# Split-precision f32r output projection for the memory cross-attention, with its weight and activation splits, ring slots and cross-engine hand-offs

A Trainium2 kernel in raw Bass, reviewed for correctness before it was run.

## The reference

~~~python
import jax, jax.numpy as jnp
from jax import lax
import numpy as np
D_MODEL = 1024
BATCH = 1
SEQ = 512
DEPTH = 1
GRID_W = 64
MEM_LEN = 256
HEAD_DIM = 64
NA_HEADS = 8
NA_WIDTH = NA_HEADS * HEAD_DIM
CONV_WIDTH = D_MODEL - NA_WIDTH
MIX_WIDTH = NA_WIDTH + CONV_WIDTH
CONV_K = 3
NA_WIN_ROWS = 8
NA_WIN_COLS = 16
MEM_HEADS = 4
MEM_HEAD_DIM = 128
MEM_WIDTH = MEM_HEADS * MEM_HEAD_DIM
N_EXPERTS = 16
EC_CAPACITY_FACTOR = 2
EXPERT_FF = 2048
LN_EPS = 1e-5
DN_ALPHA = (2 * DEPTH) ** 0.25
DN_BETA = (8 * DEPTH) ** -0.25
kernel_name = "hybrid_na2d_shortconv_memxattn_ecmoe"
def layer_norm(x, g, b):
    xf = x.astype(jnp.float32)
    mu = jnp.mean(xf, axis=-1, keepdims=True)
    var = jnp.mean(jnp.square(xf - mu), axis=-1, keepdims=True)
    return ((xf - mu) * lax.rsqrt(var + LN_EPS)).astype(x.dtype) * g + b
def window_starts(n, win):
    return jnp.clip(jnp.arange(n) - win // 2, 0, n - win)
def neighbourhood_attention(q, k, v, rpb):
    B, S, H, Dh = q.shape
    rows = S // GRID_W
    kr = min(NA_WIN_ROWS, rows)
    kc = NA_WIN_COLS
    qg = q.reshape(B, rows, GRID_W, H, Dh)
    kg = k.reshape(B, rows, GRID_W, H, Dh)
    vg = v.reshape(B, rows, GRID_W, H, Dh)
    row_idx = window_starts(rows, kr)[:, None] + jnp.arange(kr)[None, :]
    k_rows = kg[:, row_idx]
    v_rows = vg[:, row_idx]
    scores = jnp.einsum('brqhd,brjkhd->bhrqjk', qg, k_rows,
                        preferred_element_type=jnp.float32) * (Dh ** -0.5)
    dr_idx = row_idx - jnp.arange(rows)[:, None] + (NA_WIN_ROWS - 1)
    cols = jnp.arange(GRID_W)
    dc = cols[None, :] - cols[:, None]
    dc_idx = jnp.clip(dc, -(kc - 1), kc - 1) + (kc - 1)
    c_start = window_starts(GRID_W, kc)[:, None]
    col_mask = (cols[None, :] >= c_start) & (cols[None, :] < c_start + kc)
    bias = rpb[:, dr_idx[:, None, :, None], dc_idx[None, :, None, :]]
    scores = scores + bias[None].astype(jnp.float32)
    scores = jnp.where(col_mask[:, None, :], scores, jnp.finfo(jnp.float32).min)
    probs = jax.nn.softmax(scores.reshape(B, H, rows, GRID_W, kr * GRID_W), axis=-1)
    probs = probs.reshape(B, H, rows, GRID_W, kr, GRID_W).astype(v.dtype)
    out = jnp.einsum('bhrqjk,brjkhd->brqhd', probs, v_rows)
    return out.reshape(B, S, H * Dh)
def short_conv(u, w):
    rhs = w[:, None, :].astype(u.dtype)
    return lax.conv_general_dilated(u, rhs, window_strides=(1,),
                                    padding=[(CONV_K // 2, CONV_K // 2)],
                                    dimension_numbers=('NWC', 'WIO', 'NWC'),
                                    feature_group_count=u.shape[-1])
def hybrid_mixer(x, w_in, rpb, conv_w, w_out):
    B, S, _ = x.shape
    proj = x @ w_in
    splits = [NA_WIDTH, 2 * NA_WIDTH, 3 * NA_WIDTH,
              3 * NA_WIDTH + CONV_WIDTH, 3 * NA_WIDTH + 2 * CONV_WIDTH]
    q, k, v, b_gate, c_gate, h = jnp.split(proj, splits, axis=-1)
    heads = lambda t: t.reshape(B, S, NA_HEADS, HEAD_DIM)
    y_na = neighbourhood_attention(heads(q), heads(k), heads(v), rpb)
    y_conv = b_gate * short_conv(c_gate * h, conv_w)
    return jnp.concatenate([y_na, y_conv], axis=-1) @ w_out
def memory_cross_attention(x, mem, wq, wk, wv, wo):
    B, S, _ = x.shape
    M = mem.shape[1]
    q = (x @ wq).reshape(B, S, MEM_HEADS, MEM_HEAD_DIM)
    k = (mem @ wk).reshape(B, M, MEM_HEADS, MEM_HEAD_DIM)
    v = (mem @ wv).reshape(B, M, MEM_HEADS, MEM_HEAD_DIM)
    s = jnp.einsum('bshd,bmhd->bhsm', q, k,
                   preferred_element_type=jnp.float32) * (MEM_HEAD_DIM ** -0.5)
    p = jax.nn.softmax(s, axis=-1).astype(v.dtype)
    o = jnp.einsum('bhsm,bmhd->bshd', p, v).reshape(B, S, MEM_WIDTH)
    return o @ wo
def expert_choice_moe(x, w_router, w_gate, w_up, w_down):
    B, S, D = x.shape
    cap = EC_CAPACITY_FACTOR * S // N_EXPERTS
    logits = jnp.einsum('bsd,de->bse', x, w_router, preferred_element_type=jnp.float32)
    affinity = jax.nn.softmax(logits, axis=-1)
    gates, idx = lax.top_k(jnp.swapaxes(affinity, 1, 2), cap)
    xe = jax.vmap(lambda xb, ib: xb[ib])(x, idx)
    hid = jax.nn.silu(jnp.einsum('becd,edf->becf', xe, w_gate)) * \
        jnp.einsum('becd,edf->becf', xe, w_up)
    ye = jnp.einsum('becf,efd->becd', hid, w_down) * gates[..., None].astype(x.dtype)
    scatter = lambda ib, yb: jnp.zeros((S, D), yb.dtype).at[ib.reshape(-1)].add(yb.reshape(-1, D))
    return jax.vmap(scatter)(idx, ye)
def setup_inputs(seed: int = 0) -> dict:
    key = jax.random.key(seed)
    ks = jax.random.split(key, 20)
    nrm = lambda k, shape, scale: jax.random.normal(k, shape, jnp.float32) * scale
    L = DEPTH
    return {
        "x": nrm(ks[0], (BATCH, SEQ, D_MODEL), 1.0),
        "mem": nrm(ks[1], (BATCH, MEM_LEN, D_MODEL), 1.0),
        "w_in": nrm(ks[2], (L, D_MODEL, 3 * NA_WIDTH + 3 * CONV_WIDTH), D_MODEL ** -0.5),
        "na_rpb": nrm(ks[3], (L, NA_HEADS, 2 * NA_WIN_ROWS - 1, 2 * NA_WIN_COLS - 1), 0.1),
        "conv_w": nrm(ks[4], (L, CONV_K, CONV_WIDTH), CONV_K ** -0.5),
        "w_mix_out": nrm(ks[5], (L, MIX_WIDTH, D_MODEL), MIX_WIDTH ** -0.5 * DN_BETA),
        "ln1_g": 1.0 + nrm(ks[6], (L, D_MODEL), 0.02),
        "ln1_b": nrm(ks[7], (L, D_MODEL), 0.02),
        "w_mem_q": nrm(ks[8], (L, D_MODEL, MEM_WIDTH), D_MODEL ** -0.5),
        "w_mem_k": nrm(ks[9], (L, D_MODEL, MEM_WIDTH), D_MODEL ** -0.5),
        "w_mem_v": nrm(ks[10], (L, D_MODEL, MEM_WIDTH), D_MODEL ** -0.5),
        "w_mem_out": nrm(ks[11], (L, MEM_WIDTH, D_MODEL), MEM_WIDTH ** -0.5 * DN_BETA),
        "ln2_g": 1.0 + nrm(ks[12], (L, D_MODEL), 0.02),
        "ln2_b": nrm(ks[13], (L, D_MODEL), 0.02),
        "w_router": nrm(ks[14], (L, D_MODEL, N_EXPERTS), D_MODEL ** -0.5),
        "w_exp_gate": nrm(ks[15], (L, N_EXPERTS, D_MODEL, EXPERT_FF), D_MODEL ** -0.5),
        "w_exp_up": nrm(ks[16], (L, N_EXPERTS, D_MODEL, EXPERT_FF), D_MODEL ** -0.5),
        "w_exp_down": nrm(ks[17], (L, N_EXPERTS, EXPERT_FF, D_MODEL), EXPERT_FF ** -0.5 * DN_BETA),
        "ln3_g": 1.0 + nrm(ks[18], (L, D_MODEL), 0.02),
        "ln3_b": nrm(ks[19], (L, D_MODEL), 0.02),
    }
def reference(x, mem, w_in, na_rpb, conv_w, w_mix_out, ln1_g, ln1_b,
              w_mem_q, w_mem_k, w_mem_v, w_mem_out, ln2_g, ln2_b,
              w_router, w_exp_gate, w_exp_up, w_exp_down, ln3_g, ln3_b):
    for l in range(DEPTH):
        x = layer_norm(DN_ALPHA * x + hybrid_mixer(x, w_in[l], na_rpb[l], conv_w[l], w_mix_out[l]),
                       ln1_g[l], ln1_b[l])
        x = layer_norm(DN_ALPHA * x + memory_cross_attention(x, mem, w_mem_q[l], w_mem_k[l],
                                                             w_mem_v[l], w_mem_out[l]),
                       ln2_g[l], ln2_b[l])
        x = layer_norm(DN_ALPHA * x + expert_choice_moe(x, w_router[l], w_exp_gate[l],
                                                        w_exp_up[l], w_exp_down[l]),
                       ln3_g[l], ln3_b[l])
    return x
_drawn_inputs = setup_inputs
def setup_inputs(seed=0):
    import zlib
    import numpy as np
    out = dict(_drawn_inputs(seed))
    spreads = {}
    factors = {'na_rpb': 8.0,
     'ln1_b': 2.804,
     'ln3_g': 24.741,
     'ln3_b': 24.153,
     'ln2_g': 2.678,
     'ln2_b': 3.719}
    for name, (base, spread) in spreads.items():
        noise = np.random.default_rng([zlib.crc32(name.encode()), seed]).standard_normal(out[name].shape)
        drawn = base * np.exp(spread * noise) if base else spread * noise
        out[name] = __import__('jax').numpy.asarray(drawn.astype(out[name].dtype))
    for name, factor in factors.items():
        out[name] = (out[name] * factor).astype(out[name].dtype)
    return out
~~~

## The kernel before

This version passed the check below.

Parts that the change does not touch are left out, as marked.

~~~python
from contextlib import ExitStack
import concourse.bass as bass
import numpy as np
from concourse import mybir
F32 = mybir.dt.float32
F32R = mybir.dt.float32r
ALU = mybir.AluOpType
ACT = mybir.ActivationFunctionType
AX = mybir.AxisListType.X
P = 128
D, S, M = 1024, 512, 256
KT, TT, MT = D // P, S // P, M // P
GRID_W, ROWS = 64, S // 64
NAH, NAD = 8, 64
WIN_C = 16
RPB_R, RPB_C = 15, 31
CW = 512
MH = 4
E, CAP, FF = 16, 64, 2048
PAIRS = E // 2
ALPHA = float(2 ** 0.25)
EPS = 1e-5
FMIN = float(np.finfo(np.float32).min)
SLOT = 4096
SLOTS = 8
FIRST = 3
CPE = 12
CPP = 2 * CPE
RPB_N = NAH * RPB_R * RPB_C
RPB_PAD = 8
BSEG = 256
C_ID, C_TRI, C_ONE, C_RANK, C_MASK = 0, 128, 256, 384, 448
C_N = C_MASK + 3 * 2 * 16
# ... lines 34 to 43 left out
        col = 16 * g + i % 16
        start = np.clip(col - WIN_C // 2, 0, GRID_W - WIN_C)
        for a in range(2):
            key = cols[(g + a) % 4]
            ok = (key[None, :] >= start[:, None]) & (key[None, :] < start[:, None] + WIN_C)
            c[:, C_MASK + (2 * kind + a) * 16:][:, :16] = np.where(ok, 0, FMIN)
    return c
KIND = (0, 1, 1, 2)
BIAS_AT = ((8, 16), (0, 16), (0, 8))
PJ_MK, PJ_MV, PJ_C, PJ_H, PJ_B, PJ_OUT, PJ_MQ, PJ_MO = 12, 16, 18, 22, 26, 30, 38, 46
TN_MEM, TN_V, TN_NA, TN_X1, TN_MP, TN_X2, TN_AFF, TN_MASK = 0, 4, 8, 24, 32, 40, 48, 49
NU = 16
MU = 8
FILL = [[12, 13], [14, 15], [16], [17]] + [[n] for n in range(PJ_C, PJ_OUT)]
CH_MK, CH_MV, CH_OUT, CH_MQ, CH_MO, CHUNKS = 3, 4, 8, 10, 11, 12
PRE_SLOT = (0, 1, 7, 0, 1, 7, 0, 1, 7, 0, 3, 2)
PIECES = 24
PIECE_CHUNK = [c for c in (0, 1, 2, 5, 6, 7) for _ in range(4)]
PIECE_PJ = list(range(12)) + list(range(PJ_C, PJ_OUT))
OUT_K = (4, 6, 0, 2)
OUT_ORDER = [(k + 4) % KT for k in range(KT)]
POOL_GROUPS, DVE_GROUPS = (0, 1, 4, 5), (2, 3, 6, 7)
OUT_SLOT = ((1, 2), (4, 5))
MQ_GROUPS = 4
MIX = 3 + 8
def build(nc, x, mem, w_in, na_rpb, conv_w, w_mix_out, ln1_g, ln1_b, w_mem_q, w_mem_k, w_mem_v, w_mem_out,
          ln2_g, ln2_b, w_router, w_gate, w_up, w_down, ln3_g, ln3_b, consts, out):
    with ExitStack() as ctx:
        def sb(name, *shape):
            return ctx.enter_context(nc.sbuf_tensor(name, [P, *shape], F32))
        def sem(name):
            return ctx.enter_context(nc.semaphore(name))
        ring = sb("ring", SLOTS * SLOT)
        res = sb("res", TT, D)
        xT = sb("xT", KT, S)
        yt = sb("yt", SLOT)
        work = sb("work", 6 * 512)
        kv = sb("kv", 2048)
        ln = sb("ln", 2, D)
        cst = sb("cst", C_N)
        cw = sb("cw", 3, 4)
        wr = sb("wr", KT, E)
        stat = sb("stat", 96)
        def parts(name, tensor, at, *shape):
            return nc.alloc_sbuf_tensor_at(name, [P, *shape], F32R, offset=nc.lookup_mloc(tensor).addr + 4 * at)
        x_hi = parts("x_hi", xT, 0, KT, S)
        x_lo = parts("x_lo", ring, 3 * SLOT, KT, S)
        piece = parts("piece", ring, 2 * SLOT, 2, 2, KT, P)
        y_hi = parts("y_hi", yt, 0, KT, S)
        y_lo = parts("y_lo", ring, 6 * SLOT, KT, S)
        out_w = [[parts(f"out_w{n}{a}", ring, OUT_SLOT[n][a] * SLOT, 2, 4, 512) for a in range(2)] for n in range(2)]
        mq_w = [parts("mq_hi", ring, 7 * SLOT, KT, 512), parts("mq_lo", ring, 0, KT, 512)]
        na = ring[:, 4 * SLOT:]
        qz = na[:, 0:4096].rearrange("p (h t) -> p h t", h=NAH)
        kT = na[:, 4096:6144].rearrange("p (h t) -> p h t", h=4)
        vp = na[:, 6144:8192].rearrange("p (a n) -> p a n", a=4)
        memT = na[:, 8192:10240].rearrange("p (k m) -> p k m", k=KT)
        uT = na[:, 10240:12288].rearrange("p (m t) -> p m t", m=4)
        mem_tok = yt[:, 0:2048].rearrange("p (t d) -> p t d", t=MT)
        rpb_win = ln[:, :, :].rearrange("p a d -> p (a d)").rearrange("p (h n) -> p h n", h=NAH)
        taps_out = yt[:, 2048:4096].rearrange("p (m t) -> p m t", m=4)
        cq = yt[:, 0:2048].rearrange("p (h t) -> p h t", h=MH)
        oT = yt[:, 2048:4096].rearrange("p (h t) -> p h t", h=MH)
        sc = [work[:, 512 * b:512 * b + 512].rearrange("p (j n) -> p j n", j=2) for b in range(2)]
        pr = [work[:, 1024 + 512 * b:1536 + 512 * b].rearrange("p (j n) -> p j n", j=2) for b in range(2)]
        prT = [work[:, 2048 + 512 * b:2560 + 512 * b].rearrange("p (j n) -> p j n", j=4) for b in range(2)]
        kmT = kv[:, 0:1024].rearrange("p (h m) -> p h m", h=MH)
        vm = kv[:, 1024:2048].rearrange("p (a n) -> p a n", a=MT)
        ident = cst[:, C_ID:C_ID + P]
        y_acc = xT[:, :, :].rearrange("p k t -> p (k t)").rearrange("p (t d) -> p t d", t=TT)
        xeT = yt[:, 0:1024].rearrange("p (k n) -> p k n", k=KT)
        hidT = yt[:, 1024:1536].rearrange("p (s n) -> p s n", s=4)
        ye = yt[:, 1536:2560]
        scat = yt[:, 2560:3072].rearrange("p (t n) -> p t n", t=TT)
        pick = yt[:, 3072:3584].rearrange("p (t e n) -> p t e n", t=TT, e=2)
        pick_g = yt[:, 3584:4096].rearrange("p (t e n) -> p t e n", t=TT, e=2)
        silu = [work[:, 512 * b:512 * b + 512] for b in range(2)]
        hid = [work[:, 1024 + 512 * b:1536 + 512 * b] for b in range(2)]
# ... lines 122 to 140 left out
        bank = [ctx.enter_context(nc.psum_tensor(f"bank{n}", [P, 512], F32)) for n in range(8)]
        pj, ps, pt, pv = bank[0:2], bank[2:4], bank[4:6], bank[6:8]
        px = pt + pv
        rpb_pad = nc.dram_tensor("rpb_pad", [RPB_N + 2 * RPB_PAD], F32, kind="Internal").ap()
        x_in = [sem(f"x_in{t}") for t in range(TT)]
        q_in = [sem(f"q_in{m}") for m in range(4)]
        ident_in, mem_in, cst_in, small_in = (sem(n) for n in ("ident_in", "mem_in", "cst_in", "small_in"))
        half_set = sem("half_set")
        rpb_padded, rpb_in = sem("rpb_padded"), sem("rpb_in")
        ln_in = sem("ln_in")
        pre_in = {s: sem(f"pre_in{s}") for s in sorted(set(PRE_SLOT))}
        x_turned, x_hi_kept, x_lo_kept = (sem(n) for n in ("x_turned", "x_hi_kept", "x_lo_kept"))
        hi_split, lo_split = sem("hi_split"), sem("lo_split")
        out_hi, out_lo_pool, out_lo_dve = sem("out_hi"), sem("out_lo_pool"), sem("out_lo_dve")
        mq_hi_split, mq_lo_split = sem("mq_hi_split"), sem("mq_lo_split")
        att_hi, conv_gated, conv_hi, x1_hi = (sem(n) for n in ("att_hi", "conv_gated", "conv_hi", "x1_hi"))
        exp_in = [sem(f"exp_in{s}") for s in range(SLOTS)]
        exp_used = sem("exp_used")
        turned = sem("turned")
        turn_kept = [sem(f"turn_kept{b}") for b in range(2)]
        projected = sem("projected")
        proj_kept = [sem(f"proj_kept{b}") for b in range(2)]
        scored = sem("scored")
        scores_kept = [sem(f"scores_kept{b}") for b in range(2)]
        pv_done = sem("pv_done")
        att_kept = [sem(f"att_kept{b}") for b in range(2)]
        zeroed, maxed, exped, probs_ready = (sem(n) for n in ("zeroed", "maxed", "exped", "probs_ready"))
        var_ready, gained, rstd_ready, normed, scaled, shifted = (
            sem(n) for n in ("var_ready", "gained", "rstd_ready", "normed", "scaled", "shifted"))
        vec = sem("vec")
        logits_done, lmaxed, lexped, aff_ready, chosen_ready, ranked = (
# ... lines 172 to 179 left out
        pre_src = [cols512(win, 0), cols512(win, 1), cols512(win, 2), cols512(w_mem_k[0], 0), cols512(w_mem_v[0], 0),
                   cols512(win, 4), cols512(win, 5), cols512(win, 3), cols512(wmo, 0), cols512(wmo, 1),
                   cols512(w_mem_q[0], 0), w_mem_out[0].rearrange("(k p) n -> p k n", p=P)]
        def pre_chunk(c):
            s = ring[:, PRE_SLOT[c] * SLOT:(PRE_SLOT[c] + 1) * SLOT]
            return s.rearrange("p (k n) -> p k n", k=4 if c == CH_MO else KT)
        def chunk_in(eng, c):
            eng.wait_ge(pre_in[PRE_SLOT[c]], 16 * PRE_SLOT[1:c + 1].count(PRE_SLOT[c]))
        def out_group(g):
            n, k = g // 4, OUT_K[g % 4]
# ... lines 190 to 213 left out
        def _(sp):
            def load_pre(c):
                sp.dma_start(pre_chunk(c), pre_src[c]).then_inc(pre_in[PRE_SLOT[c]], 16)
            def load_exp(m, pair, j):
                sp.dma_start(exp_chunk(m), exp_src(pair, j)).then_inc(exp_in[(m + FIRST) % SLOTS], 16)
            sp.dma_start(cst[:, 0:C_TRI], consts[:, 0:C_TRI]).then_inc(ident_in, 16)
            for t in range(TT):
                sp.dma_start(res[:, t, :], x[0, P * t:P * t + P, :]).then_inc(x_in[t], 16)
            for m in range(4):
                sp.dma_start(raw_piece(m), pre_src[0][:, :, P * m:P * m + P]).then_inc(q_in[m], 16)
            load_pre(1)
            load_pre(2)
            sp.wait_ge(lo_split, 4)
            load_pre(CH_MK)
            sp.wait_ge(lo_split, 8)
            load_pre(CH_MV)
            sp.wait_ge(lo_split, 12)
            load_pre(5)
            sp.wait_ge(projected, PJ_MV)
            load_pre(6)
            sp.wait_ge(projected, PJ_C)
            load_pre(7)
            for c, done in ((CH_OUT, 16), (CH_OUT + 1, 20)):
                sp.wait_ge(lo_split, done)
                load_pre(c)
            sp.wait_ge(projected, PJ_OUT)
            load_pre(CH_MQ)
            sp.wait_ge(projected, PJ_MQ)
            load_pre(CH_MO)
            sp.wait_ge(mq_lo_split, MQ_GROUPS)
            for m in range(3):
                load_exp(m, 0, m)
            sp.wait_ge(projected, PJ_MO)
            for m in range(3, 7):
                load_exp(m, 0, m)
            sp.wait_ge(projected, PJ_MO + 8)
            load_exp(7, 0, 7)
            with sp.Fori(0, PAIRS - 1) as i:
                for j in range(CPP):
                    m = SLOTS + j
                    sp.wait_ge(exp_used, i * CPP + (j + 1))
                    load_exp(m, i + m // CPP, m % CPP)
            for j in range(CPP - SLOTS):
                sp.wait_ge(exp_used, (PAIRS - 1) * CPP + j + 1)
                load_exp(SLOTS + j, PAIRS - 1, SLOTS + j)
            for t in range(TT):
                if t < TT - 1:
                    sp.wait_ge(shifted, t + 1)
                else:
                    sp.wait_ge(normed, 2 * TT + 1)
                sp.dma_start(out[0, P * t:P * t + P, :], y_acc[:, t, :]).then_inc(stored, 16)
            sp.wait_ge(stored, 16 * TT)
        @block.gpsimd
        def _(pool):
            nc.gpsimd.memset(neg_half, -0.5).then_inc(half_set, 1)
            for p in range(PIECES):
                pool.wait_ge(hi_split, p + 1)
                nc.gpsimd.tensor_tensor(piece[:, p % 2, 1, :, :], raw_piece(p), piece[:, p % 2, 0, :, :].bitcast(F32),
                                        ALU.subtract).then_inc(lo_split, 1)
            pool.wait_ge(half_set, 1)
            def inverse_std(n):
                pool.wait_ge(var_ready, n + 1)
                nc.gpsimd.tensor_tensor(rstd(n % TT), var_eps, neg_half, ALU.pow).then_inc(rstd_ready, 1)
            def add_b(t):
                pool.wait_ge(scaled, t + 1)
                y = y_acc[:, t, :]
                nc.gpsimd.tensor_tensor(y, y, ln[:, 1, :], ALU.add).then_inc(shifted, 1)
            for i, g in enumerate(POOL_GROUPS):
                raw, hi, lo = out_group(g)
                pool.wait_ge(out_hi, g + 1)
                nc.gpsimd.tensor_tensor(lo, raw, hi.bitcast(F32), ALU.subtract).then_inc(out_lo_pool, 1)
            for n in range(3 * TT):
                inverse_std(n)
                for g in range(2 * n, min(2 * n + 2, MQ_GROUPS)):
                    k = slice(2 * g, 2 * g + 2)
                    pool.wait_ge(mq_hi_split, g + 1)
                    nc.gpsimd.tensor_tensor(mq_w[1][:, k, :], pre_chunk(CH_MQ)[:, k, :], mq_w[0][:, k, :].bitcast(F32),
                                            ALU.subtract).then_inc(mq_lo_split, 1)
                if n > 2 * TT:
                    add_b(n - 2 * TT - 1)
        @block.scalar
        def _(act):
            def load_ln(g, b):
                act.dma_start(ln[:, 0, :], g.to_broadcast([P, D])).then_inc(ln_in, 16)
                act.dma_start(ln[:, 1, :], b.to_broadcast([P, D])).then_inc(ln_in, 16)
            def load_small():
                act.dma_start(mem_tok, mem[0].rearrange("(t p) d -> p t d", p=P)).then_inc(mem_in, 16)
                act.dma_start(cst[:, C_TRI:], consts[:, C_TRI:]).then_inc(cst_in, 16)
                flat = na_rpb[0].rearrange("h r c -> (h r c)")
                act.dma_start(rpb_pad[RPB_PAD:RPB_PAD + RPB_N], flat).then_inc(rpb_padded, 16)
                act.dma_start(rpb_pad[0:RPB_PAD], flat[0:RPB_PAD]).then_inc(rpb_padded, 16)
                act.dma_start(rpb_pad[RPB_PAD + RPB_N:], flat[0:RPB_PAD]).then_inc(rpb_padded, 16)
                with nc.allow_non_contiguous_dma(reason="a few per-channel scalars"):
                    for k in range(3):
# ... lines 308 to 315 left out
            def split(p):
# ... lines 317 to 320 left out
                if p >= 2:
                    act.wait_ge(projected, PIECE_PJ[p - 2] + 1)
                nc.scalar.activation(piece[:, p % 2, 0, :, :], raw_piece(p), ACT.Copy).then_inc(hi_split, 1)
            def keep_turn(n, dst):
                act.wait_ge(turned, n + 1)
                nc.scalar.activation(dst, pt[n % 2][:, :].rearrange("p (a b) -> p a b", a=4), ACT.Copy)\
                    .then_inc(turn_kept[n % 2], 1)
            def keep_proj(n, dst, width=512):
                act.wait_ge(projected, n + 1)
                nc.scalar.activation(dst, pj[n % 2][:, 0:width], ACT.Copy).then_inc(proj_kept[n % 2], 1)
            for n in range(2 * TT):
                t, a = divmod(n, 2)
                act.wait_ge(x_turned, n + 1)
                nc.scalar.activation(x_hi[:, 4 * a:4 * a + 4, P * t:P * t + P],
                                     px[n % 4][:, :].rearrange("p (a b) -> p a b", a=4), ACT.Copy).then_inc(x_hi_kept, 1)
            split(0)
            split(1)
            load_small()
            for n in range(4):
                split(n + 2)
                if n == 0:
                    act.wait_ge(zeroed, 1)
                act.wait_ge(projected, n + 1)
                for j in range(2):
                    h = slice(64 * j, 64 * j + 64)
                    last = nc.scalar.activation(qz[h, 2 * n + j, :].rearrange("p (g r c) -> p g r c", g=4, r=ROWS),
                                                pj[n % 2][h, :].rearrange("p (r g c) -> p g r c", r=ROWS, g=4),
                                                ACT.Copy, scale=NAD ** -0.5)
                last.then_inc(proj_kept[n % 2], 1)
            load_bias()
            for n in range(4, 8):
# ... lines 352 to 355 left out
            for m in range(4):
                n = 8 + m
                if m < 2:
                    split(n + 2)
                act.wait_ge(projected, n + 1)
                src = pj[n % 2]
                nc.scalar.activation(uT[:, m, 0:P].rearrange("p (r g c) -> p r g c", r=ROWS, g=2),
                                     key_tokens(src[:, :], 0), ACT.Copy)
                nc.scalar.activation(uT[:, m, P:S].rearrange("p (a r x) -> p a r x", a=3, r=ROWS),
                                     src[:, :].rearrange("p (r c) -> p r c", r=ROWS)[:, :, 8:56]
                                     .rearrange("p r (a x) -> p a r x", a=3), ACT.Copy).then_inc(proj_kept[n % 2], 1)
            for m in range(4):
                keep_turn(TN_V + m, vp[:, :, P * m:P * m + P])
            def keep_att(hp):
                act.wait_ge(pv_done, 4 * hp + 4)
                nc.scalar.activation(y_hi[:, hp, :].rearrange("p (r g c) -> p g r c", r=ROWS, g=4),
                                     pv[hp % 2][:, :].rearrange("p (g r c) -> p g r c", g=4, r=ROWS), ACT.Copy)\
                    .then_inc(att_hi, 1)
            def split_out(g):
                raw, hi, _ = out_group(g)
                nc.scalar.activation(hi, raw, ACT.Copy).then_inc(out_hi, 1)
            for u in range(NU):
                act.wait_ge(maxed, u + 1)
# ... lines 379 to 385 left out
                for n in FILL[u]:
# ... lines 387 to 392 left out
                    elif n >= PJ_B:
                        act.wait_ge(conv_gated, n - PJ_B + 1)
                        nc.scalar.activation(y_hi[:, 4 + n - PJ_B, :], pj[n % 2][:, :], ACT.Copy).then_inc(conv_hi, 1)
                if u >= 2:
                    act.wait_ge(pv_done, u - 1)
# ... lines 398 to 407 left out
            load_ln(ln1_g, ln1_b)
            act.wait_ge(projected, PJ_OUT)
            split_out(2)
            split_out(3)
# ... lines 412 to 418 left out
            for g in range(MQ_GROUPS):
                k = slice(2 * g, 2 * g + 2)
                nc.scalar.activation(mq_w[0][:, k, :], pre_chunk(CH_MQ)[:, k, :], ACT.Copy).then_inc(mq_hi_split, 1)
            def keep_x1(t):
                for a in range(2):
                    n = TN_X1 + 2 * t + a
                    act.wait_ge(turned, n + 1)
                    nc.scalar.activation(x_hi[:, 4 * a:4 * a + 4, P * t:P * t + P],
                                         pt[n % 2][:, :].rearrange("p (a b) -> p a b", a=4), ACT.Copy).then_inc(x1_hi, 1)
            def mem_exp(v):
                b = v % 2
                act.wait_ge(maxed, NU + v + 1)
                act.wait_ge(turned, TN_MP + v - 1 if v >= 2 else TN_NA + NU)
                for j in range(2):
                    nc.scalar.activation(pr[b][:, j, :], ps[b][:, M * j:M * j + M], ACT.Exp,
                                         bias=nmax[b][:, j:j + 1], scale=float(P) ** -0.5,
                                         accum_out=ssum[b][:, j:j + 1]).then_inc(exped, 1)
            def keep_mem(v):
                t, hp = divmod(v, 2)
                act.wait_ge(pv_done, NU + v + 1)
                nc.scalar.activation(oT[:, 2 * hp:2 * hp + 2, P * t:P * t + P],
                                     pv[v % 2][:, 0:256].rearrange("p (j n) -> p j n", j=2), ACT.Copy)\
                    .then_inc(att_kept[v % 2], 1)
            for t in range(3):
                keep_x1(t)
            for h in range(MH):
                keep_proj(PJ_MQ + h, cq[:, h, 0:256], 256)
            keep_x1(3)
            mem_exp(0)
            mem_exp(1)
            for h in range(MH):
                keep_proj(PJ_MQ + 4 + h, cq[:, h, 256:512], 256)
            act.wait_ge(normed, TT)
            load_ln(ln2_g, ln2_b)
            for v in range(MU):
                if v >= 2:
                    act.wait_ge(pv_done, NU + v - 1)
                keep_turn(TN_MP + v, prT[v % 2])
                if v + 2 < MU:
                    mem_exp(v + 2)
                if v:
                    keep_mem(v - 1)
            keep_mem(MU - 1)
            for n in range(2 * TT - 1):
                t, a = divmod(n, 2)
                keep_turn(TN_X2 + n, xT[:, 4 * a:4 * a + 4, P * t:P * t + P])
            act.wait_ge(normed, 2 * TT)
            load_ln(ln3_g, ln3_b)
# ... lines 467 to 471 left out
            with act.Fori(0, PAIRS) as i:
                for e in range(2):
# ... lines 474 to 481 left out
                    for n in range(2):
                        nc.scalar.activation(ye[64 * e:64 * e + 64, 512 * n:512 * n + 512],
                                             bank[5][64 * n:64 * n + 64, :], ACT.Copy).then_inc(ye_kept, 1)
            for t in range(TT - 1):
                act.wait_ge(gained, 2 * TT + t + 1)
                act.wait_ge(rstd_ready, 2 * TT + t + 1)
                nc.scalar.activation(y_acc[:, t, :], y_acc[:, t, :], ACT.Copy, scale=rstd(t)).then_inc(scaled, 1)
        @block.tensor
        def _(pe):
            def turn(n, blocks):
# ... lines 492 to 495 left out
                mm.then_inc(turned, 1)
            def project(n, k, lhs, rhs, width=512):
                if n >= 2:
                    pe.wait_ge(proj_kept[n % 2], n // 2)
                for c in range(k):
                    mm = nc.tensor.matmul(pj[n % 2][:, 0:width], lhs(c), rhs(c), start=c == 0, stop=c == k - 1)
                mm.then_inc(projected, 1)
            def from_x(p):
                n = PIECE_PJ[p]
                hi, lo = piece[:, p % 2, 0], piece[:, p % 2, 1]
                if n >= 2:
                    pe.wait_ge(proj_kept[n % 2], n // 2)
                pe.wait_ge(hi_split, p + 1)
                for k in range(KT):
# ... lines 510 to 513 left out
                for k in range(KT):
                    mm = nc.tensor.matmul(pj[n % 2][:, :], lo[:, k, :], x_hi[:, k, :], start=False, stop=k == KT - 1)
                mm.then_inc(projected, 1)
            def turns_kept(n):
                for b in range(2):
# ... lines 519 to 539 left out
            for m in range(4):
                pe.wait_ge(proj_kept[m % 2], (8 + m) // 2 + 1)
                turn(TN_V + m, [(uT[:, m, P * a:P * a + P], P, P) for a in range(4)])
            def filler(n):
# ... lines 544 to 569 left out
            def na_pv(u):
# ... lines 571 to 575 left out
                if g == 0 and hp >= 2:
                    pe.wait_ge(att_kept[hp % 2], hp // 2)
                for j in range(2):
                    for a in range(2):
# ... lines 580 to 594 left out
            def mix_out(t):
                for c in range(2):
                    n = PJ_OUT + 2 * t + c
                    pe.wait_ge(proj_kept[n % 2], n // 2)
                    for i, k in enumerate(OUT_ORDER):
                        if t == 0 and i % 2 == 0:
# ... lines 601 to 606 left out
                        if t == 0 and k == 3:
                            pe.wait_ge(att_kept[1], 2)
                        w = out_w[c][i // 4]
                        yh, yl = (y[:, k, P * t:P * t + P] for y in (y_hi, y_lo))
# ... lines 611 to 613 left out
                        mm = nc.tensor.matmul(acc, yl, w[:, 0, k % 4, :], start=False, stop=i == KT - 1)
                    mm.then_inc(projected, 1)
            def turn_res(first, t, done):
                pe.wait_ge(normed, done)
                for a in range(2):
                    turn(first + 2 * t + a, [(res[:, t, P * k:P * k + P], P, P) for k in range(4 * a, 4 * a + 4)])
            def mem_q(half):
                turns_kept(TN_X1 + 4 * half + 3)
                for h in range(MH):
                    n = PJ_MQ + 4 * half + h
                    pe.wait_ge(proj_kept[n % 2], n // 2)
                    for k in range(KT):
                        wh, wl = (w[:, k, P * h:P * h + P] for w in mq_w)
# ... lines 627 to 630 left out
                        mm = nc.tensor.matmul(acc, wl, xh, start=False, stop=k == KT - 1)
                    mm.then_inc(projected, 1)
            pe.wait_ge(att_kept[0], 2)
            pe.wait_ge(att_kept[1], 1)
            for b in range(2):
                pe.wait_ge(proj_kept[b], PJ_OUT // 2)
            mix_out(0)
            mix_out(1)
# ... lines 639 to 645 left out
            def mem_scores(v):
                t, hp = divmod(v, 2)
                n = PJ_MQ + 4 * (t // 2) + 3
                for b in range(2):
                    pe.wait_ge(proj_kept[b], n // 2 + 1)
                if v < 2:
                    pe.wait_ge(scores_kept[v % 2], NU // 2)
# ... lines 653 to 657 left out
                                          start=True, stop=True)
                mm.then_inc(scored, 1)
            def mem_pv(v):
                t, hp = divmod(v, 2)
                n = TN_MP + v
                pe.wait_ge(turn_kept[n % 2], n // 2 + 1)
                pe.wait_ge(att_kept[v % 2], 2 + v // 2)
                for j in range(2):
                    for a in range(2):
                        mm = nc.tensor.matmul(pv[v % 2][:, P * j:P * j + P], vm[:, a, P * (2 * hp + j):P * (2 * hp + j) + P],
                                              prT[v % 2][:, 2 * j + a, :], start=a == 0, stop=a == 1)
                mm.then_inc(pv_done, 1)
            def mem_out(t):
                for b in range(2):
                    pe.wait_ge(att_kept[b], 2 + t + 1)
                for n in range(2):
                    project(PJ_MO + 2 * t + n, MH, lambda k: oT[:, k, P * t:P * t + P],
                            lambda k: pre_chunk(CH_MO)[:, k, 512 * n:512 * n + 512])
            turn_res(TN_X1, 3, 4)
            mem_scores(0)
            mem_scores(1)
            mem_q(1)
            chunk_in(pe, CH_MO)
            for v in range(MU):
                turn_probs(TN_MP + v, v % 2, NU + v + 1)
                if v + 2 < MU:
                    mem_scores(v + 2)
                if v:
                    mem_pv(v - 1)
                if v in (3, 5, 7):
                    mem_out((v - 3) // 2)
            mem_pv(MU - 1)
            mem_out(3)
            pe.wait_ge(exped, 2 * (NU + MU))
            pe.wait_ge(small_in, 64)
            pe.wait_ge(cst_in, 16)
            turn_res(TN_X2, 0, TT + 1)
            for t in range(TT):
# ... lines 696 to 777 left out
        def _(dve):
# ... lines 779 to 813 left out
            def taps(m):
# ... lines 815 to 818 left out
                link(nc.vector.scalar_tensor_tensor(y[:, 0:S - 1], u[:, 1:S], cw[:, 2, m:m + 1], y[:, 0:S - 1], ALU.mult, ALU.add))
            def att_low(hp):
                def grid(v):
                    return v.rearrange("p (r g c) -> p g r c", r=ROWS, g=4)
                dve.wait_ge(att_hi, hp + 1)
                src = pv[hp % 2][:, :].rearrange("p (g r c) -> p g r c", g=4, r=ROWS)
                nc.vector.tensor_tensor(grid(y_lo[:, hp, :]), src, grid(y_hi[:, hp, :].bitcast(F32)), ALU.subtract)\
                    .then_inc(att_kept[hp % 2], 1)
            dve.wait_ge(small_in, 64)
            dve.wait_ge(rpb_in, 16 * ROWS)
            dve.wait_ge(cst_in, 16)
            for u in range(NU):
# ... lines 831 to 844 left out
                for n in FILL[u]:
                    if PJ_H <= n < PJ_B:
                        m = n - PJ_H
                        dve.wait_ge(projected, n + 1)
                        dve.wait_ge(proj_kept[(PJ_C + m) % 2], (PJ_C + m) // 2 + 1)
                        nc.vector.tensor_tensor(uT[:, m, :], pj[n % 2][:, :], uT[:, m, :], ALU.mult)\
                            .then_inc(proj_kept[n % 2], 1)
                    elif n >= PJ_B:
                        dve.wait_ge(projected, n + 1)
                        nc.vector.tensor_tensor(pj[n % 2][:, :], pj[n % 2][:, :], taps_out[:, n - PJ_B, :], ALU.mult)\
                            .then_inc(conv_gated, 1)
# ... lines 856 to 859 left out
                for n in FILL[u]:
                    if n >= PJ_B:
                        dve.wait_ge(conv_hi, n - PJ_B + 1)
                        nc.vector.tensor_tensor(y_lo[:, 4 + n - PJ_B, :], pj[n % 2][:, :],
                                                y_hi[:, 4 + n - PJ_B, :].bitcast(F32), ALU.subtract)\
                            .then_inc(proj_kept[n % 2], 1)
            for g in DVE_GROUPS:
                raw, hi, lo = out_group(g)
                dve.wait_ge(out_hi, g + 1)
                nc.vector.tensor_tensor(lo, raw, hi.bitcast(F32), ALU.subtract).then_inc(out_lo_dve, 1)
                if g == 3:
                    att_low(3)
            def norm(buf, t, nth):
                link(nc.vector.bn_aggr(mv, bn.rearrange("p a n -> p (a n)")))
                if nth:
                    dve.wait_ge(rstd_ready, nth)
                nc.vector.tensor_scalar(var_eps, mv[:, 1:2], EPS, None, ALU.add).then_inc(var_ready, 1)
                dve.wait_ge(ln_in, 32 * (nth // TT + 1))
                row = buf[:, t, :]
                nc.vector.scalar_tensor_tensor(row, row, mv[:, 0:1], ln[:, 0, :], ALU.subtract, ALU.mult).then_inc(gained, 1)
                dve.wait_ge(gained, nth + 1)
                if nth < 2 * TT or t == TT - 1:
                    dve.wait_ge(rstd_ready, nth + 1)
                    nc.vector.scalar_tensor_tensor(row, row, rstd(t), ln[:, 1, :], ALU.mult, ALU.add).then_inc(normed, 1)
            def add_half(first, t, a):
                n = first + 2 * t + a
                dve.wait_ge(projected, n + 1)
                r = res[:, t, 512 * a:512 * a + 512]
                nc.vector.scalar_tensor_tensor(r, r, ALPHA, pj[n % 2][:, :], ALU.mult, ALU.add)\
                    .then_inc(proj_kept[n % 2], 1)
                dve.wait_ge(proj_kept[n % 2], n // 2 + 1)
                link(nc.vector.bn_stats(bn[:, a, :], r))
            def x1_low(t):
# ... lines 893 to 899 left out
            for t in range(TT):
                for a in range(2):
                    add_half(PJ_OUT, t, a)
                norm(res, t, t)
                if t:
                    x1_low(t - 1)
            x1_low(TT - 1)
            def mem_max(v):
                b = v % 2
                dve.wait_ge(scored, NU + v + 1)
                dve.wait_ge(exped, 2 * (NU + v - 1))
                link(nc.vector.tensor_reduce(nmax[b], ps[b][:, :].rearrange("p (j n) -> p j n", j=2), AX, ALU.max, negate=True))
                nc.vector.tensor_scalar(nmax[b], nmax[b], float(P) ** -0.5, None, ALU.mult).then_inc(maxed, 1)
            mem_max(0)
            mem_max(1)
            normalise(NU)
            for v in range(MU):
                t = (v - 4) // 2
                if v + 1 < MU:
                    normalise(NU + v + 1)
                if v in (4, 6):
                    add_half(PJ_MO, t, 0)
                    add_half(PJ_MO, t, 1)
                if v + 2 < MU:
                    mem_max(v + 2)
                if v in (5, 7):
                    norm(res, t, TT + t)
            for t in range(2, TT):
                for a in range(2):
                    add_half(PJ_MO, t, a)
                norm(res, t, TT + t)
            keep_turn(TN_X2 + 2 * TT - 1, xT[:, 4:8, P * (TT - 1):])
            lg = ps[0][:, 0:TT * E].rearrange("p (t e) -> p t e", t=TT)
            def per_tile(a):
                return bass.AP(a.tensor, a.offset, [list(a.ap[0]), [1, TT], [0, E]])
            dve.wait_ge(logits_done, 1)
            link(nc.vector.tensor_reduce(lmax, lg, AX, ALU.max))
            nc.vector.tensor_tensor(aff, lg, per_tile(lmax), ALU.subtract).then_inc(lmaxed, 1)
            dve.wait_ge(lexped, 1)
            link(nc.vector.tensor_reduce(lsum, aff, AX, ALU.add))
            link(nc.vector.reciprocal(lrec, lsum))
            nc.vector.tensor_tensor(aff, aff, per_tile(lrec), ALU.mult).then_inc(aff_ready, 1)
            dve.wait_ge(aff_ready, 1)
# ... lines 943 to 946 left out
            for _ in range(CAP // 8):
                link(nc.vector.max(top8, afft))
                link(nc.vector.match_replace(afft, top8, afft, -1.0))
            nc.vector.tensor_scalar(chosen, afft, 0.0, None, ALU.is_lt).then_inc(chosen_ready, 1)
            dve.wait_ge(turned, TN_MASK + 1)
            nc.vector.tensor_copy(mask_tok, pt[TN_MASK % 2][:, :].rearrange("p (t n) -> p t n", t=TT)[:, :, 0:E])\
# ... lines 953 to 960 left out
            with dve.Fori(0, PAIRS) as i:
# ... lines 962 to 974 left out
                for e in range(2):
                    if e:
                        dve.wait_ge(mixed, i * MIX + 3)
                        nc.vector.tensor_copy(scat, pv[0][:, :].rearrange("p (t n) -> p t n", t=TT)).then_inc(mix_kept, 1)
                    for g in range(2):
                        dve.wait_ge(exp_used, i * CPP + (CPE * e + 4 * g + 4))
                        dve.wait_ge(silu_done, i * 4 + (2 * e + g + 1))
                        nc.vector.tensor_tensor(hid[g], bank[2 * g + 1][:, :], silu[g], ALU.mult).then_inc(hid_ready, 1)
                for c in range(2 * TT):
                    t, n = divmod(c, 2)
                    dve.wait_ge(mixed, i * MIX + (c + 4))
                    y = y_acc[:, t, 512 * n:512 * n + 512]
                    nc.vector.tensor_tensor(y, pv[(c + 1) % 2][:, :], y, ALU.add).then_inc(mix_kept, 1)
            dve.wait_ge(mix_kept, PAIRS * MIX + 1)
            for t in range(TT):
# ... lines 990 to 995 left out
_INS = ["x", "mem", "w_in", "na_rpb", "conv_w", "w_mix_out", "ln1_g", "ln1_b", "w_mem_q", "w_mem_k", "w_mem_v",
        "w_mem_out", "ln2_g", "ln2_b", "w_router", "w_exp_gate", "w_exp_up", "w_exp_down", "ln3_g", "ln3_b"]
def kernel(**inputs):
# ... lines 999 to 1002 left out
    for name in _INS:
# ... lines 1004 to 1008 left out
        args.append(nc.dram_tensor(f"in_{name}", a.shape, F32, kind="ExternalInput").ap())
    arrays["shape_consts"] = shape_constants()
    args.append(nc.dram_tensor("shape_consts", [P, C_N], F32, kind="ExternalInput").ap())
    args.append(nc.dram_tensor("out_0", [1, S, D], F32, kind="ExternalOutput").ap())
# ... lines 1013 to 1016 left out
~~~

## The change

The fp32 matmuls of the memory attention's output projection become three f32r matmuls per head (high·high, high·low, low·high), as the mixer output and memory query projections already do. ScalarE writes the rounded high parts of `w_mem_out` and of the attention output. GpSimd subtracts to get the weight's low part, and VectorE subtracts to get the activation's low part straight from PSUM. The raw weight moves to ring slot 5 so that its parts can use slots 1 and 2, and the first expert loads are held back to match.

~~~diff
--- before.py
+++ after.py
@@ -55,17 +55,18 @@
 NU = 16
 MU = 8
 FILL = [[12, 13], [14, 15], [16], [17]] + [[n] for n in range(PJ_C, PJ_OUT)]
 CH_MK, CH_MV, CH_OUT, CH_MQ, CH_MO, CHUNKS = 3, 4, 8, 10, 11, 12
-PRE_SLOT = (0, 1, 7, 0, 1, 7, 0, 1, 7, 0, 3, 2)
+PRE_SLOT = (0, 1, 7, 0, 1, 7, 0, 1, 7, 0, 3, 5)
 PIECES = 24
 PIECE_CHUNK = [c for c in (0, 1, 2, 5, 6, 7) for _ in range(4)]
 PIECE_PJ = list(range(12)) + list(range(PJ_C, PJ_OUT))
 OUT_K = (4, 6, 0, 2)
 OUT_ORDER = [(k + 4) % KT for k in range(KT)]
 POOL_GROUPS, DVE_GROUPS = (0, 1, 4, 5), (2, 3, 6, 7)
 OUT_SLOT = ((1, 2), (4, 5))
 MQ_GROUPS = 4
+MO_GROUPS = MH
 MIX = 3 + 8
 def build(nc, x, mem, w_in, na_rpb, conv_w, w_mix_out, ln1_g, ln1_b, w_mem_q, w_mem_k, w_mem_v, w_mem_out,
           ln2_g, ln2_b, w_router, w_gate, w_up, w_down, ln3_g, ln3_b, consts, out):
     with ExitStack() as ctx:
@@ -92,8 +93,11 @@
         y_hi = parts("y_hi", yt, 0, KT, S)
         y_lo = parts("y_lo", ring, 6 * SLOT, KT, S)
         out_w = [[parts(f"out_w{n}{a}", ring, OUT_SLOT[n][a] * SLOT, 2, 4, 512) for a in range(2)] for n in range(2)]
         mq_w = [parts("mq_hi", ring, 7 * SLOT, KT, 512), parts("mq_lo", ring, 0, KT, 512)]
+        o_hi = parts("o_hi", yt, 2048, MH, S)
+        o_lo = parts("o_lo", xT, 0, MH, S)
+        mo_w = [parts("mo_hi", ring, SLOT, MH, D), parts("mo_lo", ring, 2 * SLOT, MH, D)]
         na = ring[:, 4 * SLOT:]
         qz = na[:, 0:4096].rearrange("p (h t) -> p h t", h=NAH)
         kT = na[:, 4096:6144].rearrange("p (h t) -> p h t", h=4)
         vp = na[:, 6144:8192].rearrange("p (a n) -> p a n", a=4)
@@ -102,9 +106,8 @@
         mem_tok = yt[:, 0:2048].rearrange("p (t d) -> p t d", t=MT)
         rpb_win = ln[:, :, :].rearrange("p a d -> p (a d)").rearrange("p (h n) -> p h n", h=NAH)
         taps_out = yt[:, 2048:4096].rearrange("p (m t) -> p m t", m=4)
         cq = yt[:, 0:2048].rearrange("p (h t) -> p h t", h=MH)
-        oT = yt[:, 2048:4096].rearrange("p (h t) -> p h t", h=MH)
         sc = [work[:, 512 * b:512 * b + 512].rearrange("p (j n) -> p j n", j=2) for b in range(2)]
         pr = [work[:, 1024 + 512 * b:1536 + 512 * b].rearrange("p (j n) -> p j n", j=2) for b in range(2)]
         prT = [work[:, 2048 + 512 * b:2560 + 512 * b].rearrange("p (j n) -> p j n", j=4) for b in range(2)]
         kmT = kv[:, 0:1024].rearrange("p (h m) -> p h m", h=MH)
@@ -152,8 +155,9 @@
         x_turned, x_hi_kept, x_lo_kept = (sem(n) for n in ("x_turned", "x_hi_kept", "x_lo_kept"))
         hi_split, lo_split = sem("hi_split"), sem("lo_split")
         out_hi, out_lo_pool, out_lo_dve = sem("out_hi"), sem("out_lo_pool"), sem("out_lo_dve")
         mq_hi_split, mq_lo_split = sem("mq_hi_split"), sem("mq_lo_split")
+        mo_hi_split, mo_lo_split, mem_hi = sem("mo_hi_split"), sem("mo_lo_split"), sem("mem_hi")
         att_hi, conv_gated, conv_hi, x1_hi = (sem(n) for n in ("att_hi", "conv_gated", "conv_hi", "x1_hi"))
         exp_in = [sem(f"exp_in{s}") for s in range(SLOTS)]
         exp_used = sem("exp_used")
         turned = sem("turned")
@@ -240,15 +244,18 @@
             load_pre(CH_MQ)
             sp.wait_ge(projected, PJ_MQ)
             load_pre(CH_MO)
             sp.wait_ge(mq_lo_split, MQ_GROUPS)
-            for m in range(3):
-                load_exp(m, 0, m)
+            load_exp(0, 0, 0)
+            load_exp(1, 0, 1)
+            sp.wait_ge(mo_lo_split, MO_GROUPS)
+            load_exp(2, 0, 2)
             sp.wait_ge(projected, PJ_MO)
-            for m in range(3, 7):
+            for m in range(3, 6):
                 load_exp(m, 0, m)
             sp.wait_ge(projected, PJ_MO + 8)
-            load_exp(7, 0, 7)
+            for m in range(6, 8):
+                load_exp(m, 0, m)
             with sp.Fori(0, PAIRS - 1) as i:
                 for j in range(CPP):
                     m = SLOTS + j
                     sp.wait_ge(exp_used, i * CPP + (j + 1))
@@ -288,8 +295,13 @@
                     k = slice(2 * g, 2 * g + 2)
                     pool.wait_ge(mq_hi_split, g + 1)
                     nc.gpsimd.tensor_tensor(mq_w[1][:, k, :], pre_chunk(CH_MQ)[:, k, :], mq_w[0][:, k, :].bitcast(F32),
                                             ALU.subtract).then_inc(mq_lo_split, 1)
+                if n == TT - 1:
+                    for h in range(MO_GROUPS):
+                        pool.wait_ge(mo_hi_split, h + 1)
+                        nc.gpsimd.tensor_tensor(mo_w[1][:, h, :], pre_chunk(CH_MO)[:, h, :],
+                                                mo_w[0][:, h, :].bitcast(F32), ALU.subtract).then_inc(mo_lo_split, 1)
                 if n > 2 * TT:
                     add_b(n - 2 * TT - 1)
         @block.scalar
         def _(act):
@@ -435,20 +447,22 @@
                                          accum_out=ssum[b][:, j:j + 1]).then_inc(exped, 1)
             def keep_mem(v):
                 t, hp = divmod(v, 2)
                 act.wait_ge(pv_done, NU + v + 1)
-                nc.scalar.activation(oT[:, 2 * hp:2 * hp + 2, P * t:P * t + P],
+                nc.scalar.activation(o_hi[:, 2 * hp:2 * hp + 2, P * t:P * t + P],
                                      pv[v % 2][:, 0:256].rearrange("p (j n) -> p j n", j=2), ACT.Copy)\
-                    .then_inc(att_kept[v % 2], 1)
+                    .then_inc(mem_hi, 1)
             for t in range(3):
                 keep_x1(t)
             for h in range(MH):
                 keep_proj(PJ_MQ + h, cq[:, h, 0:256], 256)
             keep_x1(3)
             mem_exp(0)
             mem_exp(1)
+            chunk_in(act, CH_MO)
             for h in range(MH):
                 keep_proj(PJ_MQ + 4 + h, cq[:, h, 256:512], 256)
+                nc.scalar.activation(mo_w[0][:, h, :], pre_chunk(CH_MO)[:, h, :], ACT.Copy).then_inc(mo_hi_split, 1)
             act.wait_ge(normed, TT)
             load_ln(ln2_g, ln2_b)
             for v in range(MU):
                 if v >= 2:
@@ -669,16 +683,24 @@
                 mm.then_inc(pv_done, 1)
             def mem_out(t):
                 for b in range(2):
                     pe.wait_ge(att_kept[b], 2 + t + 1)
-                for n in range(2):
-                    project(PJ_MO + 2 * t + n, MH, lambda k: oT[:, k, P * t:P * t + P],
-                            lambda k: pre_chunk(CH_MO)[:, k, 512 * n:512 * n + 512])
+                for c in range(2):
+                    n = PJ_MO + 2 * t + c
+                    pe.wait_ge(proj_kept[n % 2], n // 2)
+                    for h in range(MH):
+                        oh, ol = (o[:, h, P * t:P * t + P] for o in (o_hi, o_lo))
+                        wh, wl = (w[:, h, 512 * c:512 * c + 512] for w in mo_w)
+                        acc = pj[n % 2][:, :]
+                        nc.tensor.matmul(acc, oh, wh, start=h == 0, stop=False)
+                        nc.tensor.matmul(acc, oh, wl, start=False, stop=False)
+                        mm = nc.tensor.matmul(acc, ol, wh, start=False, stop=h == MH - 1)
+                    mm.then_inc(projected, 1)
             turn_res(TN_X1, 3, 4)
             mem_scores(0)
             mem_scores(1)
             mem_q(1)
-            chunk_in(pe, CH_MO)
+            pe.wait_ge(mo_lo_split, MO_GROUPS)
             for v in range(MU):
                 turn_probs(TN_MP + v, v % 2, NU + v + 1)
                 if v + 2 < MU:
                     mem_scores(v + 2)
@@ -911,20 +933,29 @@
                 link(nc.vector.tensor_reduce(nmax[b], ps[b][:, :].rearrange("p (j n) -> p j n", j=2), AX, ALU.max, negate=True))
                 nc.vector.tensor_scalar(nmax[b], nmax[b], float(P) ** -0.5, None, ALU.mult).then_inc(maxed, 1)
             mem_max(0)
             mem_max(1)
+            def mem_low(v):
+                t, hp = divmod(v, 2)
+                at = (slice(None), slice(2 * hp, 2 * hp + 2), slice(P * t, P * t + P))
+                dve.wait_ge(mem_hi, v + 1)
+                nc.vector.tensor_tensor(o_lo[at], pv[v % 2][:, 0:256].rearrange("p (j n) -> p j n", j=2),
+                                        o_hi[at].bitcast(F32), ALU.subtract).then_inc(att_kept[v % 2], 1)
             normalise(NU)
             for v in range(MU):
                 t = (v - 4) // 2
                 if v + 1 < MU:
                     normalise(NU + v + 1)
+                if v:
+                    mem_low(v - 1)
                 if v in (4, 6):
                     add_half(PJ_MO, t, 0)
                     add_half(PJ_MO, t, 1)
                 if v + 2 < MU:
                     mem_max(v + 2)
                 if v in (5, 7):
                     norm(res, t, TT + t)
+            mem_low(MU - 1)
             for t in range(2, TT):
                 for a in range(2):
                     add_half(PJ_MO, t, a)
                 norm(res, t, TT + t)
~~~

## The check

The check is the build for the chip, then a run in the instruction-level simulator with its race detector on. The run must end, and the outputs must be finite and agree with the reference within bounds. The ways it can end:

A. it passes
B. a data race: two accesses to the same memory (SBUF, PSUM or DRAM) that nothing orders, a PSUM bank conflict among them
C. a semaphore race: a wait that different increments can meet, or an increment or clear that is not ordered with a wait and can change what the wait sees
D. deadlock or hang: instructions wait on each other for ever, whether the build finds the cycle, the simulator stops, or the run times out
E. NaN or inf turns up in an output or on the way
F. wrong values: finite, but they differ from the reference by more than the check allows
G. a read of memory that was never written or still holds another tile's data, or an access out of bounds
H. the build refuses the kernel: no space, an operand or instruction that the hardware rules do not allow, or a check of the builder such as low-precision accumulation
I. the chip stops the program with an error

## The review, before the run

**Least trusted place: the order of `mem_low`, `mem_max`, `mem_exp` and `keep_mem` across VectorE and ScalarE.** Before the change, ScalarE alone emptied `pv` in this phase, and VectorE never waited for it to do so. Now VectorE waits on `mem_hi` in the middle of its loop.

VectorE, trip v, runs `normalise(NU + v + 1)`, then `mem_low(v - 1)`, then (at v 4 and 6) `add_half`, then `mem_max(v + 2)`. ScalarE, trip v, runs `keep_turn(TN_MP + v, ...)`, then `mem_exp(v + 2)`, then `keep_mem(v - 1)`.

At v = 0 neither `mem_low` nor `keep_mem` runs. VectorE does `mem_max(2)`, which brings `maxed` to NU + 3 = 19, and ScalarE's `mem_exp(2)` passes.

At v = 1:
- ScalarE finishes `keep_turn(TN_MP + 1)` and enters `mem_exp(3)`. Its `act.wait_ge(maxed, NU + v + 1)` is `maxed >= 20`. Only `mem_max(3)` supplies the 20th increment.
- VectorE finishes `normalise(NU + 2)`, whose exponentials came from `mem_exp(2)`. It then enters `mem_low(0)` and waits at `dve.wait_ge(mem_hi, v + 1)`, that is `mem_hi >= 1`. Its `mem_max(3)` stands after this wait.
- `mem_hi` is incremented only by `keep_mem`, and `keep_mem(0)` stands after `mem_exp(3)` in ScalarE's trip 1.

So ScalarE waits for `mem_max(3)` behind `mem_low(0)`, and VectorE waits for `keep_mem(0)` behind `mem_exp(3)`. Both queues run in order and no third engine increments either semaphore. TensorE can finish `mem_pv(0)`, but it then starves for `probs_ready` at `turn_probs(TN_MP + 3, ...)`. The cycle does not depend on timing. Putting `mem_low(v - 1)` after `mem_max(v + 2)`, or `keep_mem` before `mem_exp`, would break it.

**Does something fail earlier?**
- Slot 5: the raw weight is loaded after `sp.wait_ge(projected, PJ_MQ)`, so `mix_out` has finished with `out_w[1]`. `chunk_in` expects 16 × 1 on `pre_in[5]`, which is correct.
- Slots 1 and 2: `mo_hi` and `mo_lo` overwrite `out_w[0]`. ScalarE writes only after `chunk_in(act, CH_MO)`, which follows PJ_MQ. GpSimd writes only after `mo_hi_split`. Both are ordered.
- Expert loads: m = 0..7 go to slots 3, 4, 5, 6, 7, 0, 1, 2. Slot 5 waits for `mo_lo_split`, slots 6, 7 and 0 for PJ_MO, and slots 1 and 2 for `PJ_MO + 8`. All are safe.
- `mo_lo_split`: four increments against a wait of four. GpSimd does this work after `inverse_std(3)`, so the norms that precede `mem_q(1)` are not blocked. `mem_q(1)` needs the kept x1 turns (`turns_kept`) and the `keep_proj` calls, and neither waits for `mo_lo_split`, so there is no cycle there.
- `o_lo` over `x_hi`: `mem_low(0)` follows `mem_pv(0)`, which TensorE issues after `mem_q(1)`, the last reader of `x_hi`. The x2 turns that refill `xT` come after `mem_out(3)`.
- `o_hi` covers the same words as the removed `oT`, and every visible use of `oT` is replaced.
- `pv` banks: VectorE reads only after ScalarE's `mem_hi`, and TensorE's next write waits on `att_kept[v % 2] >= 2 + v // 2`. ScalarE and VectorE do not read the bank together, so the PSUM collision that the Trainium skill's PSUM page describes does not arise.
- `att_kept` targets in `mem_out(t)`: 2 from neighbourhood attention plus t + 1. These are right, and VectorE is now the only engine that increments them.
- Shapes and dtypes: each matmul is [128,128] by [128,512] in f32r and fits one 2 KiB bank. `start` is set only on the first of 12 matmuls and `stop` only on the last.
- Numerics: only low·low is dropped, as in the existing projections.

Nothing found before VectorE's trip 1 should stop the build or raise a race.

Chances: A 2%, B 1%, C 1%, D 94%, E 0.3%, F 0.7%, G 0.3%, H 0.5%, I 0.2%.

Forecast: D

## The result

The version deadlocked.

~~~text
DeadlockException: Deadlock detected!
simulate(): machine quiescent with 17 timeline(s) still parked — deadlock:
  core 0 I-106: parked on SemWait { wait: SyncWait { sync_type: semaphore, id: 150, ant_name: Some("projected"), wait_mode: sem_ge_imm, wait_value: Some(54), wait_reg: None }, receive_overhead_ns: 0 }
  core 0 I-2512: parked on SemWait { wait: SyncWait { sync_type: semaphore, id: 162, ant_name: Some("probs_ready"), wait_mode: sem_ge_imm, wait_value: Some(20), wait_reg: None }, receive_overhead_ns: 12 }
  core 0 I-3606: parked on SemWait { wait: SyncWait { sync_type: semaphore, id: 133, ant_name: Some("mem_hi"), wait_mode: sem_ge_imm, wait_value: Some(1), wait_reg: None }, receive_overhead_ns: 7 }
  core 0 I-3608: parked on DeviceAcquire { device: Engine { engine: DVE, component: WAIT_STAGE }, role: OTHER, parts: DeviceParts { mask: 65535, mode: 0 } }
  core 0 I-3950: parked on DeviceAcquire { device: Engine { engine: Pool, component: WAIT_STAGE }, role: OTHER, parts: DeviceParts { mask: 65535, mode: 0 } }
  core 0 I-403: parked on SemWait { wait: SyncWait { sync_type: semaphore, id: 163, ant_name: Some("var_ready"), wait_mode: sem_ge_imm, wait_value: Some(5), wait_reg: None }, receive_overhead_ns: 35 }
  core 0 I-405: parked on DeviceAcquire { device: Engine { engine: Pool, component: WAIT_STAGE }, role: OTHER, parts: DeviceParts { mask: 65535, mode: 0 } }
  core 0 I-407: parked on DeviceAcquire { device: Engine { engine: Pool, component: WAIT_STAGE }, role: OTHER, parts: DeviceParts { mask: 65535, mode: 0 } }
  core 0 I-409: parked on DeviceAcquire { device: Engine { engine: Pool, component: WAIT_STAGE }, role: OTHER, parts: DeviceParts { mask: 65535, mode: 0 } }
  core 0 I-411: parked on DeviceAcquire { device: Engine { engine: Pool, component: WAIT_STAGE }, role: OTHER, parts: DeviceParts { mask: 65535, mode: 0 } }
  core 0 I-413: parked on DeviceAcquire { device: Engine { engine: Pool, component: WAIT_STAGE }, role: OTHER, parts: DeviceParts { mask: 65535, mode: 0 } }
  core 0 I-415: parked on DeviceAcquire { device: Engine { engine: Pool, component: WAIT_STAGE }, role: OTHER, parts: DeviceParts { mask: 65535, mode: 0 } }
  core 0 I-417: parked on DeviceAcquire { device: Engine { engine: Pool, component: WAIT_STAGE }, role: OTHER, parts: DeviceParts { mask: 65535, mode: 0 } }
  core 0 I-797: parked on SemWait { wait: SyncWait { sync_type: semaphore, id: 160, ant_name: Some("maxed"), wait_mode: sem_ge_imm, wait_value: Some(20), wait_reg: None }, receive_overhead_ns: 4 }
~~~

## The repair

A later version passed the same check. Against the failing version:

~~~diff
--- before.py
+++ after.py
@@ -939,25 +939,25 @@
                 at = (slice(None), slice(2 * hp, 2 * hp + 2), slice(P * t, P * t + P))
                 dve.wait_ge(mem_hi, v + 1)
                 nc.vector.tensor_tensor(o_lo[at], pv[v % 2][:, 0:256].rearrange("p (j n) -> p j n", j=2),
                                         o_hi[at].bitcast(F32), ALU.subtract).then_inc(att_kept[v % 2], 1)
             normalise(NU)
             for v in range(MU):
                 t = (v - 4) // 2
                 if v + 1 < MU:
                     normalise(NU + v + 1)
-                if v:
-                    mem_low(v - 1)
                 if v in (4, 6):
                     add_half(PJ_MO, t, 0)
                     add_half(PJ_MO, t, 1)
                 if v + 2 < MU:
                     mem_max(v + 2)
+                if v:
+                    mem_low(v - 1)
                 if v in (5, 7):
                     norm(res, t, TT + t)
             mem_low(MU - 1)
             for t in range(2, TT):
                 for a in range(2):
                     add_half(PJ_MO, t, a)
                 norm(res, t, TT + t)
             keep_turn(TN_X2 + 2 * TT - 1, xT[:, 4:8, P * (TT - 1):])
             lg = ps[0][:, 0:TT * E].rearrange("p (t e) -> p t e", t=TT)
~~~

## Which parts matter

Each of these was run through the same check:

- only the part of the repair at lines 948 to 949 (from `if v:`) of the failing version: deadlocked, as before
- only the part of the repair at lines 955 to 955 (from `if v in (5, 7):`) of the failing version: deadlocked, as before

## Why

The fault is an order inversion between two in-order queues in the memory-attention phase. The change made VectorE wait for ScalarE at a point where ScalarE was already waiting for later VectorE work.

**Code order, trip v = 1.** ScalarE runs `keep_turn(TN_MP + v, prT[v % 2])`, then `mem_exp(v + 2)`, then `keep_mem(v - 1)`. VectorE in the failing version runs `normalise(NU + v + 1)`, then `mem_low(v - 1)`, then `mem_max(v + 2)`.

- ScalarE reaches `mem_exp(3)` and waits at `act.wait_ge(maxed, NU + v + 1)`, which is 16 + 3 + 1 = 20. The 20th increment comes from `mem_max(3)`, which on VectorE stands after `mem_low(0)`.
- VectorE reaches `mem_low(0)` and waits at `dve.wait_ge(mem_hi, v + 1)`, which is 1. The first `mem_hi` increment comes from `keep_mem(0)`, which on ScalarE stands after `mem_exp(3)`.

Trip 0 escapes because `if v:` skips both `mem_low` and `keep_mem`, while `mem_max(2)` brings `maxed` to 19 for `mem_exp(2)`.

**The tool's list agrees.** I-797 is parked on `maxed` at 20 and I-3606 on `mem_hi` at 1, the two halves of the cycle. The other waits follow from it:

- `probs_ready` at 20 is the third argument of `turn_probs(TN_MP + v, v % 2, NU + v + 1)` for v = 3. TensorE has run through its trip 2, so `mem_pv(0)` is issued and the data for `keep_mem(0)` is not what is missing.
- `projected` at 54 is SP at `PJ_MO + 8`. SP has therefore passed `sp.wait_ge(mo_lo_split, MO_GROUPS)`, so the weight split completed.
- `var_ready` at 5 is GpSimd in `inverse_std(4)`, waiting for a norm that VectorE has not reached.

**The repair** moves `if v:` / `mem_low(v - 1)` from before `mem_max(v + 2)` to after it. In trip 1 VectorE now runs `mem_max(3)` first. `maxed` reaches 20, `mem_exp(3)` and `keep_mem(0)` run, and `mem_low(0)` is released. The same holds in each later trip with a `mem_max`. The `add_half` calls at v = 4 and 6 still find their inputs possible: `mem_out(0)` needs `mem_low(0)` and `mem_low(1)`, done in VectorE trips 1 and 2, and `mem_out(1)` needs `mem_low(2)` and `mem_low(3)`, done in trips 3 and 4. This cures the cycle, because one of the two waits no longer precedes the other's release. The repaired version passed.

**Both halves of the move are needed, as the part runs show.** With only the insertion, the early `mem_low(0)` is still there and the same cycle closes. With only the deletion, the run deadlocks too. By the code, `mem_low` is then called only for v = 7, so `att_kept[0]` stays at the 2 that `att_low` left, and `mem_pv(2)` needs `2 + v // 2` = 3. The tool text of the two part runs is not printed, so that second reason is read from the code.

The repair touches no slot assignment, expert load, weight split or matmul group. Those parts of the change have nothing to do with the deadlock.

Two points remain open. The tool reports 17 parked timelines and lists 14. The bodies of `normalise` and `turn_probs` are left out above. Neither affects the two-wait cycle.

## On a chip

A chip would hang too: both waits are in the program, and only instructions behind them on the two queues can release them. This rests on the code and on the Trainium skill, which says that the ScalarE and VectorE queues are strict FIFO (page "TensorE: Matmul & The Clock Gate") and names unsatisfiable semaphore waits as a cause of kernel hangs (page "Debugging Trainium Hangs"). No chip run is shown.

## The review in hindsight

The review was right, and the deciding step was writing out both engines' trips in code order and putting numbers in. It found `mem_exp(3)` needing `maxed >= 20` ahead of `keep_mem(0)`, and `mem_low(0)` needing `mem_hi >= 1` ahead of `mem_max(3)`. The tool names exactly these two values, and also the `probs_ready` starvation that the review placed at `turn_probs(TN_MP + 3, ...)`.

It also named the cure that passed, `mem_low(v - 1)` after `mem_max(v + 2)`. Its alternative, `keep_mem` before `mem_exp`, was not run.

One sentence is loose. It says that VectorE "never waited for it to do so" before the change. No direct wait is visible, but VectorE already depended on `keep_mem` through TensorE: `add_half(PJ_MO, ...)` waits on `projected` from `mem_out`, which waits on `att_kept`. That older dependence came late enough to be harmless. The new wait is a direct one in trip 1, and it comes too early.

## What to carry to other kernels

When a change splits one engine's step into a two-engine hand-off, write out the per-trip order of both in-order queues and check that no wait's release stands behind a wait on the other queue that can itself be released only by work behind the first wait. In a software-pipelined loop, start with the first trip in which both guarded calls of the hand-off run: trip 0 was clean here and trip 1 closed the cycle. Correct increment totals do not help if the order is wrong, since every count in this change was reachable once `mem_low` stood after `mem_max`. A repair that moves a call has two halves, and here the deletion alone and the insertion alone each still deadlocked.
